# A change to a kernel

A Trainium2 kernel in Tile. Each change is traced through the code before it is run; then its result is given, and at the end why.

## The inputs

From the reference program:

~~~python
D_MODEL = 1024
BATCH = 1
SEQ = 512
DEPTH = 2
GRID_W = 64
CTX_LEN = 256
HEAD_DIM = 64
NA_HEADS = 8
NA_WIDTH = NA_HEADS * HEAD_DIM
WIN_R = 8
WIN_C = 16
GQA_Q_HEADS = 8
GQA_KV_HEADS = 2
GQA_GROUP = GQA_Q_HEADS // GQA_KV_HEADS
GQA_WIDTH = GQA_Q_HEADS * HEAD_DIM
GQA_KV_WIDTH = GQA_KV_HEADS * HEAD_DIM
Q_BLOCK = 128
ROPE_THETA = 10000.0
ROT_AXIS = HEAD_DIM // 2
EPS = 1e-6
SPLIT_SIZES = (NA_WIDTH, NA_WIDTH, GQA_KV_WIDTH, GQA_KV_WIDTH,
               NA_WIDTH, GQA_WIDTH, NA_WIDTH, GQA_WIDTH, D_MODEL, D_MODEL)
KV_COLS = 2 * NA_WIDTH + 2 * GQA_KV_WIDTH
IN_COLS = sum(SPLIT_SIZES)
kernel_name = "hybrid_na_gqa_prefix_dit"
_drawn_inputs = setup_inputs
def setup_inputs(seed: int = 0) -> dict:
    key = jax.random.key(seed)
    ks = jax.random.split(key, 16)
    f32 = jnp.float32
    nrm = lambda k, shape, s: jax.random.normal(k, shape, f32) * s
    return {
        "x": nrm(ks[0], (BATCH, SEQ, D_MODEL), 1.0),
        "c": nrm(ks[1], (BATCH, D_MODEL), 1.0),
        "ctx": nrm(ks[2], (BATCH, CTX_LEN, D_MODEL), 1.0),
        "c_ctx": nrm(ks[3], (D_MODEL,), 1.0),
        "w_ada": nrm(ks[4], (DEPTH, D_MODEL, 3 * D_MODEL), D_MODEL ** -0.5),
        "b_ada": nrm(ks[5], (DEPTH, 3 * D_MODEL), 0.02),
        "norm_g": 1.0 + nrm(ks[6], (DEPTH, D_MODEL), 0.05),
        "w_in": nrm(ks[7], (DEPTH, D_MODEL, IN_COLS), D_MODEL ** -0.5),
        "q_norm_a": 1.0 + nrm(ks[8], (DEPTH, HEAD_DIM), 0.05),
        "k_norm_a": 1.0 + nrm(ks[9], (DEPTH, HEAD_DIM), 0.05),
        "q_norm_b": 1.0 + nrm(ks[10], (DEPTH, HEAD_DIM), 0.05),
        "k_norm_b": 1.0 + nrm(ks[11], (DEPTH, HEAD_DIM), 0.05),
        "rpb": nrm(ks[12], (DEPTH, NA_HEADS, 2 * WIN_R - 1, 2 * WIN_C - 1), 0.1),
        "w_o_a": nrm(ks[13], (DEPTH, NA_WIDTH, D_MODEL), NA_WIDTH ** -0.5),
        "w_o_b": nrm(ks[14], (DEPTH, GQA_WIDTH, D_MODEL), GQA_WIDTH ** -0.5),
        "w_out": nrm(ks[15], (DEPTH, D_MODEL, D_MODEL), D_MODEL ** -0.5),
    }
def setup_inputs(seed=0):
    import zlib
    import numpy as np
    out = dict(_drawn_inputs(seed))
    spreads = {}
    factors = {'b_ada': 3.645,
     'norm_g': 3.98,
     'q_norm_a': 8.0,
     'k_norm_a': 8.0,
     'q_norm_b': 8.0,
     'k_norm_b': 8.0,
     'rpb': 8.0}
    for name, (base, spread) in spreads.items():
        noise = np.random.default_rng([zlib.crc32(name.encode()), seed]).standard_normal(out[name].shape)
        drawn = base * np.exp(spread * noise) if base else spread * noise
        out[name] = __import__('jax').numpy.asarray(drawn.astype(out[name].dtype))
    for name, factor in factors.items():
        out[name] = (out[name] * factor).astype(out[name].dtype)
    return out
~~~

## The kernel

This version passes the check below. Parts that the changes do not touch are left out, as marked.

~~~python
from contextlib import ExitStack
import concourse.bass as bass
import concourse.tile as tile
from concourse import mybir
from concourse._compat import with_exitstack
F32 = mybir.dt.float32
F32R = mybir.dt.float32r
AF = mybir.ActivationFunctionType
ALU = mybir.AluOpType
AX = mybir.AxisListType.X
DM = 1024
NLAT = 512
# ... lines 13 to 15 left out
GRID_W = 64
ROWS = 8
KT = DM // 128
# ... lines 19 to 25 stand in the diff
    return ap.bitcast(F32R)
# ... lines 27 to 34 stand in the diff
    cp = es.enter_context(tc.tile_pool(name="cp", bufs=1))
# ... lines 36 to 42 stand in the diff
        uid[0] += 1
# ... lines 44 to 64 stand in the diff
    xs1 = drp.tile([NLAT, DM], F32, name="xs1")
    def x_src(t):
# ... lines 67 to 94 stand in the diff
    G.memset(ones, 1.0)
    cth = stp.tile([16, 128], F32, name="cth")
    S.activation(cth, crow, AF.Tanh, scale=0.5)
    csl = stp.tile([16, 128], F32, name="csl")
# ... lines 99 to 115 stand in the diff
    def mod_finish(l, sums, k0, k1):
        for v in range(2):
            sh, sc = modc[:, l, v, k0:k1], modc[:, l, v, 8 + k0:8 + k1]
            V.tensor_tensor(sh, sums[:, 0, :, v], gcol[:, 16 * l + k0:16 * l + k1], ALU.add)
            V.tensor_tensor(sc, sums[:, 1, :, v], gcol[:, 16 * l + 8 + k0:16 * l + 8 + k1], ALU.add)
            V.tensor_scalar(sc, sc, 1.0, 32.0, ALU.add, ALU.mult)
            V.tensor_tensor(sc, sc, gcol[:, 32 + 8 * l + k0:32 + 8 * l + k1], ALU.mult)
    def ada_half(half, pool):
        row = pool.tile([4, 2, 512], F32, tag="row", name=nm("row"), bufs=1)
        for part in range(2):
            pt = psw()
            c0 = 1024 * part + 512 * half
            for k in range(KT):
                w = pool.tile([128, 512], F32, tag="rawx", name=nm("rawx"), bufs=8)
                nc.sync.dma_start(w, w_ada[0, 128 * k:128 * k + 128, c0:c0 + 512])
                hi = wp.tile([128, 512], F32R, tag="whi", name=nm("whi"))
                S.copy(hi, w)
                lo = wp.tile([128, 512], F32R, tag="wlo", name=nm("wlo"))
                (G if k % 3 == 2 else V).tensor_tensor(lo, w, F(hi), ALU.subtract)
# ... lines 135 to 141 stand in the diff
                            row[:, part, 128 * f:128 * f + 128], ident[0:4, 0:4])
        sums = pool.tile([128, 2, 4, 2], F32, tag="sums", name=nm("sums"))
        pv = pt.rearrange("p (a f v) -> p a f v", a=2, f=4)
        V.tensor_copy(sums, pv[:, :, :, 0:2])
        V.tensor_tensor(sums, sums, pv[:, :, :, 2:4], ALU.add)
        mod_finish(0, sums, 4 * half, 4 * half + 4)
    def ada_steps(l, col0, nv, pool, done):
        st = {}
        def step(k):
            if k == 0:
                st["a"] = [pool.tile([128, 512], F32, tag=f"acc{v}", name=nm("acc"), bufs=1) for v in range(nv)]
            w = pool.tile([128, 512], F32, tag="rawb", name=nm("rawb"), bufs=2)
            nc.sync.dma_start(w, w_ada[l, 128 * k:128 * k + 128, col0:col0 + 512])
            for v, a in enumerate(st["a"]):
                if k == 0:
                    V.tensor_scalar(a, w, scol[:, k, v:v + 1], None, ALU.mult)
                else:
                    V.scalar_tensor_tensor(a, w, scol[:, k, v:v + 1], a, ALU.mult, ALU.add)
            if k == KT - 1:
                done(st["a"])
        return [lambda k=k: step(k) for k in range(KT)]
    def ada_cols(l, pool):
        sums = cp.tile([128, 2, 8, 2], F32, name=nm("sums"), tag="sums")
# ... lines 165 to 171 stand in the diff
                                 ones[:, 0:1], start=True, stop=True)
                f0 = 4 * (ch % 2)
                V.tensor_copy(sums[:, ch // 2, f0:f0 + 4, :], pt.rearrange("p (f v) -> p f v", v=2))
                if ch == 3:
                    mod_finish(l, sums, 0, 8)
            res += ada_steps(l, 512 * ch, 2, pool, done)
        return res
    def ada_gate(l, pool, nv):
        gv = pool.tile([128, nv, DM], F32, tag="gate", name=nm("gate"), bufs=1)
        brow = pool.tile([128, DM], F32, tag="brow", name=nm("brow"), bufs=1)
        nc.sync.dma_start(brow, b_ada[l:l + 1, 2048:3072].to_broadcast([128, DM]))
        res = []
# ... lines 184 to 190 stand in the diff
                    V.tensor_scalar(g, g, 0.5, None, ALU.mult)
            res += ada_steps(l, 2048 + 512 * ch, nv, pool, done)
        return gv, res
    def rstd(ss, n, eps_n, w):
        a = sp.tile([128, 8], F32, tag="rsa", name=nm("rsa"))
        G.tensor_scalar(a[:, :w], ss, eps_n, None, ALU.add)
        b = sp.tile([128, 8], F32, tag="rsb", name=nm("rsb"))
        G.tensor_tensor(b[:, :w], a[:, :w], ehalf[:, :w], ALU.pow)
        return b[:, :w]
    def make_hx(l, t, xt, hx, pool):
        full = pool.tile([128, 8, 128], F32, tag="full", name=nm("full"), bufs=2)
# ... lines 202 to 213 stand in the diff
                kk = 4 * h + k
                S.activation(full[:, kk, :], pt[:, 128 * k:128 * k + 128], AF.Identity,
                             bias=modc[:, l, v, kk:kk + 1], scale=modc[:, l, v, 8 + kk:9 + kk])
            hi = hx[0][h].rearrange("p (k n) -> p k n", k=4)[:, :, 128 * t:128 * t + 128]
            lo = hx[1][h].rearrange("p (k n) -> p k n", k=4)[:, :, 128 * t:128 * t + 128]
# ... lines 219 to 233 stand in the diff
            (S.copy if h else V.tensor_copy)(d, pt.rearrange("p (k n) -> p k n", k=4))
    def start_mod(k, yT, hx):
        d = yT[k // 4].rearrange("p (k n) -> p k n", k=4)[:, k % 4, :]
        for v, (n0, n1) in enumerate(((0, 512), (512, 768))):
            V.tensor_scalar(d[:, n0:n1], d[:, n0:n1], modc[:, 0, v, 8 + k:9 + k], modc[:, 0, v, k:k + 1],
                            ALU.mult, ALU.add)
# ... lines 240 to 248 stand in the diff
            S.copy(hi[:, :n], raw[:, :n])
            lo = wp.tile([128, 512], F32R, tag="wlo", name=nm("wlo"))
            e = lo_eng(k)
            e.tensor_tensor(lo[:, :n], raw[:, :n], F(hi[:, :n]), ALU.subtract)
            res.append((hi, lo))
        return res
    pool_lo = lambda k: G
    mix_lo = lambda k: V if k % 2 == 1 else G
    def hx_k(hx, part, k):
        return hx[part][k // 4].rearrange("p (k n) -> p k n", k=4)[:, k % 4, :]
    def mm3(ps, lhs, rhs, first, last):
# ... lines 260 to 272 stand in the diff
        nk = len(w)
        for k in range(nk):
            hi, lo = a(0, k), a(1, k)
# ... lines 276 to 286 stand in the diff
        return rstd(ss[:, :nh], nh, HD * EPS, nh)
    def mul_heads(dst, ps, rs, nh):
        V.tensor_tensor(dst.rearrange("p (h d) -> p h d", d=64),
                        ps.rearrange("p (h d) -> p h d", d=64),
                        rs.unsqueeze(2).to_broadcast([128, nh, 64]), ALU.mult)
    def evac_na(dst):
        def f(t, ps):
            rs = head_rstd(ps, 8)
            mul_heads(dst[:, 512 * t:512 * t + 512], ps, rs, 8)
        return f
    def split_v(ps, hi, lo, hi_src=None):
        S.copy(R(hi), ps)
        V.tensor_tensor(R(lo), ps, hi, ALU.subtract)
    def evac_va(dsts):
        def f(t, ps):
            d = dsts[t // 3].rearrange("p (t n) -> p t n", t=3)[:, t % 3, :]
            d = d.rearrange("p (r q d) -> p r q d", q=4, d=64)
            s = ps.rearrange("p (r e d) -> p r e d", e=2, d=64)
            hi, lo = d[:, :, 0:4:3, :], d[:, :, 1:3, :]
            split_v(s, hi, lo)
# ... lines 307 to 332 stand in the diff
        grow = (gbc[:, 2 * l, :], gk8)
        with tc.tile_pool(name=f"rot{l}", bufs=1) as rp:
            cosn = rp.tile([128, 2, 4, 64], F32, name=nm("cosn"))
            nc.sync.dma_start(cosn, rope)
            for i in range(2):
# ... lines 338 to 353 stand in the diff
            tok_proj(w, 512, a_hx, t, evac_va(va))
            run(bg, per_bg)
        qa = big("qa")
        w = load_w(W, C_AQ, 512, KT, mix_lo)
        for t in range(qt):
            tok_proj(w, 512, a_hx, t, evac_na(qa))
# ... lines 360 to 366 stand in the diff
                st = {}
                def evac(f, n0, n1, ps):
                    d = dst.rearrange("p (f n) -> p f n", f=4)[:, f, n0:n1]
                    S.activation(d, ps, AF.Tanh, scale=0.5)
                    V.scalar_tensor_tensor(d, d, 1.0, ps, ALU.add, ALU.mult)
                def ld():
                    st["w"] = load_w(W, col0, 512, KT, pool_lo)
                res = [ld]
                for f in range(4):
                    for n0, n1 in spans:
                        res.append(lambda f=f, n0=n0, n1=n1: chan_proj(st["w"], f, a_hx, n0, n1, evac))
                return res
            def g_pieces(col0, dst):
                st = {}
# ... lines 381 to 383 left out
                def ld():
                    st["w"] = load_w(W, col0, 512, KT, pool_lo)
                res = [ld]
                for f in range(4):
# ... lines 388 to 399 stand in the diff
                    else:
                        T.transpose(pt[:, c0:c0 + 128], src, ident)
                hi = att["p"].tile([128, 512], F32R, tag="pth", name=nm("pth"))
                lo = att["p"].tile([128, 512], F32R, tag="ptl", name=nm("ptl"))
                S.copy(hi[:, n0:n1], pt[:, n0:n1])
                V.tensor_tensor(lo[:, n0:n1], pt[:, n0:n1], F(hi[:, n0:n1]), ALU.subtract)
                return hi, lo
# ... lines 407 to 413 stand in the diff
            def split_rows(src, hi, lo, g):
                if len(src.shape) == 3:
                    hi, lo = (a.rearrange("p (s n) -> p s n", n=64) for a in (hi, lo))
                if g is None:
                    S.copy(hi, src)
                    V.tensor_tensor(lo, src, F(hi), ALU.subtract)
                else:
                    S.activation(hi, src, AF.Copy, scale=g)
                    V.scalar_tensor_tensor(lo, src, g, F(hi), ALU.mult, ALU.subtract)
            def rows(a, half):
                return a[64 * half:64 * half + 64]
            def stage_k(ps, c0, c1, kh, kl, g):
# ... lines 426 to 429 left out
            def stage_q(ps, c0, c1, qs, g, half):
                for e in range(2):
                    gg = None if g is None else rows(g, e)
                    split_rows(rows(ps, e), rows(qs[e], half(e))[:, c0:c1], rows(qs[e], 1 - half(e))[:, c0:c1], gg)
            def k_tiles():
                kh = [att["p"].tile([128, 768], F32R, tag=f"kh{e}", name=nm("kh"), bufs=1) for e in range(2)]
                kl = [att["p"].tile([128, 768], F32R, tag=f"kl{e}", name=nm("kl"), bufs=1) for e in range(2)]
                for e in range(2):
                    V.tensor_scalar(rows(kl[e], 1 - e).rearrange("p (a b) -> p a b", b=128),
                                    rows(ones, 1 - e).unsqueeze(1).to_broadcast([64, 6, 128]),
                                    0.0, None, ALU.mult)
                return kh, kl
            def q_tiles():
                n = 768 if first else 512
# ... lines 444 to 450 stand in the diff
            def scores(ps, q, kh, kl, cuts):
                for c0, n, sl in cuts:
                    T.matmul(ps[:, c0:c0 + n], q, sl(kh), start=True, stop=False)
                    T.matmul(ps[:, c0:c0 + n], q, sl(kl), start=False, stop=True)
            def cut(a, b):
                return lambda k: k[:, a:b]
            def ctx_scores(q, kh, kl):
                pss = ps_score()
                for i in range(2):
                    scores(pss, q[:, 512 + 128 * i:640 + 128 * i], kh, kl,
                           [(256 * i, 256, cut(512, 768))])
                mx = sp.tile([128, 2], F32, tag="mx", name=nm("mx"), bufs=4)
                V.tensor_reduce(mx, pss.rearrange("p (i n) -> p i n", i=2), AX, ALU.max, negate=True)
                p = p_tile()
                r = sp.tile([128, 2], F32, tag="r", name=nm("r"), bufs=4)
                for i in range(2):
                    S.activation(p[:, 256 * i:256 * i + 256], pss[:, 256 * i:256 * i + 256], AF.Exp,
                                 bias=mx[:, i:i + 1], accum_out=r[:, i:i + 1])
                softmax_tail(p, 512, r, [(0, 256), (256, 512)])
                return p
            def ctx_values(p, vsl, dst, e):
# ... lines 472 to 478 stand in the diff
                head_out(po, e, dst)
# ... lines 480 to 494 stand in the diff
            bedg = att["p"].tile([128, 512], F32, tag="bedg", name=nm("bedg"), bufs=1)
            V.memset(bint[:, 256:512], 0.0)
# ... lines 497 to 499 left out
            def load_bias(h):
                nc.sync.dma_start(bint[:, 0:256], bias_int[l, h])
                for i in range(2):
                    nc.sync.dma_start(bedg[64 * i:64 * i + 64, 128 * i:128 * i + 128],
                                        bias_edge[l, h, 64 * i:64 * i + 64])
            def na_stage(j, kh, kl):
                qs = q_tiles()
                cs = slice(128 * j, 128 * j + 128)
# ... lines 508 to 521 stand in the diff
                return qs
            def na_scores(h, q, kh, kl):
                load_bias(h)
                ps_ = []
                for i in range(4):
                    pss = ps_score()
                    qi = q[:, 128 * i:128 * i + 128]
                    if i == 0:
                        scores(pss, qi, kh, kl, [(0, 128, cut(0, 128)), (128, 384, cut(384, 768))])
                    else:
                        o = 128 * (i - 1)
                        step = 512 - o
                        def sl(k, o=o, step=step):
                            a = k[:, o:o + 256]
                            return bass.AP(tensor=a.tensor, offset=a.offset,
                                           ap=[a.ap[0], [step, 2], [1, 256]])
                        for kk, b in ((kh, True), (kl, False)):
                            T.matmul(pss.rearrange("p (s n) -> p s n", s=2), qi, sl(kk), start=b, stop=not b)
                    p = p_tile()
                    mx = sp.tile([128, 2], F32, tag="mx", name=nm("mx"), bufs=4)
                    V.tensor_tensor_reduce(p[:, :512], pss, bedg if i == 0 else bint, -1.0, 3e38,
                                           ALU.add, ALU.min, mx[:, 0:1])
# ... lines 544 to 550 stand in the diff
                pe, p0, p1, p2 = ps_
                e = h % 2
# ... lines 553 to 559 stand in the diff
                        [(pe[:, c0:c0 + 128], None)]
                        + [(pp[:, c0:c0 + 128], 64 + 128 * i) for i, pp in enumerate((p0, p1, p2))])
                    T.matmul(po, vsl(4 + k), hi, start=k == 0, stop=False)
                    T.matmul(po, vsl(4 + k), lo, start=False, stop=False)
                hi, lo = transpose_split([(pe[:, 0:128], None), (p0[:, 0:128], 64), (p0[:, 128:256], 192),
                                          (p1[:, 0:128], 320)], 0, 448)
                for a in (hi, lo):
                    T.matmul(po[:, 0:192], vsl(0), a[:, 0:192], start=False, stop=False)
                    T.matmul(po[:, 64:320], vsl(1), a[:, 192:448], start=False, stop=False)
                hi, lo = transpose_split([(pe[:, 128:256], None), (p1[:, 128:256], 64), (p2[:, 0:128], 192),
# ... lines 570 to 576 left out
            def pipeline(fill, scores_of, values_of):
                per = -(-len(fill) // 8)
                prev = None
                for h in range(8):
                    st = scores_of(h)
# ... lines 582 to 589 left out
            def na_first(h):
# ... lines 591 to 595 left out
                return ps_, ctx_scores(q, akh[e], akl[e]) if first else None
            def values_of(dst, f):
                def g(h, st):
                    vsl = f(h, st[0])
                    if first:
                        e = h % 2
                        zv = dst.rearrange("p (f n) -> p f n", f=4)
                        ctx_values(st[1], vsl, zv[64 * e:64 * e + 64, h // 2, 512:768], e)
                return g
# ... lines 605 to 611 stand in the diff
                rs = head_rstd(ps[:, 0:128], 2)
                if t < 4:
# ... lines 614 to 618 left out
                S.copy(R(d[:, :, 0, :]), s)
                S.copy(R(d[:, :, 2, :]), s)
                V.tensor_tensor(R(d[:, :, 1, :]), s, d[:, :, 0, :], ALU.subtract)
            w = load_w(W, C_BKV, 256, KT, mix_lo)
            for t in range(6):
                tok_proj(w, 256, a_hx, t, evac_bkv)
            qb = big("qb")
            w = load_w(W, C_BQ, 512, KT, mix_lo)
            def evac_bq(t, ps):
# ... lines 628 to 631 left out
                else:
                    rope_heads(d, ps, rs, 8, gbc[:, 2 * l, :], None)
# ... lines 634 to 639 stand in the diff
            gkh, gkl = k_tiles()
            load_k(lambda t: kb[:, t, :], gkh, gkl, None)
            qv = qb.rearrange("p (t n) -> p t n", t=6)
            def gq_stage(j):
# ... lines 644 to 650 stand in the diff
                return qs
            def gq_scores(q, kh, kl):
                ps_ = []
                for i in range(4):
                    pss = ps_score(768)
                    scores(pss, q[:, 128 * i:128 * i + 128], kh, kl,
                           [(0, 512, cut(0, 512)), (512, 256, cut(512, 768))])
                    p = p_tile()
                    mx = sp.tile([128, 2], F32, tag="mx", name=nm("mx"), bufs=4)
# ... lines 660 to 673 stand in the diff
                    T.matmul(po, vsl(k), hi, start=k == 0, stop=False)
                    T.matmul(po, vsl(k), lo, start=False, stop=k == 5)
                zv = zb.rearrange("p (f n) -> p f n", f=4)
                head_out(po, e, zv[64 * e:64 * e + 64, h // 2, 0:512])
                return vsl
            def gq_first(h):
# ... lines 680 to 684 left out
                return ps_, ctx_scores(q, gkh[kv], gkl[kv]) if first else None
            run(fill, 1 + len(spans))
# ... lines 687 to 693 stand in the diff
            fill = g_pieces(C_GB, tgb[0]) + g_pieces(C_GA + 512, tga[1]) + g_pieces(C_GB + 512, tgb[1])
            per_bg = -(-len(bg) // len(fill))
            while fill:
                run(fill, 1)
                run(bg, per_bg)
            run(bg, len(bg))
            def hilo(src, name):
                hi, lo = big(name + "h"), big(name + "l")
                sv = src.rearrange("p (f n) -> p f n", f=4)
                hv = hi.rearrange("p (f n) -> p f n", f=4)
                lv = lo.rearrange("p (f n) -> p f n", f=4)
# ... lines 705 to 712 left out
            for half in range(2):
                ta = tga[half].rearrange("p (f n) -> p f n", f=4)
# ... lines 715 to 735 left out
            for t in range(nt):
                xt = xv[t // 3][:, t % 3, :]
# ... lines 738 to 740 left out
            for n in range(2):
                w = load_w(w_out[l], 512 * n, 512, KT, mix_lo)
                def evac_o(t, ps, n=n):
                    cs = slice(512 * n, 512 * n + 512)
                    t1 = mp.tile([128, 512], F32, tag="t1", name=nm("t1"), bufs=2)
                    V.tensor_tensor(t1, ps, gv[:, 0 if t < 4 else 1, cs], ALU.mult)
                    xt = xts[t]
                    V.tensor_tensor(xt[:, cs], xt[:, cs], t1, ALU.add)
                    if not first:
                        nc.sync.dma_start(o_lat[16 * t:16 * t + 16][:, :, cs], xt[:, cs])
# ... lines 751 to 786 stand in the diff
    inside = (du >= 0) & (du <= 15)
    ro = kr[None, :] - qr[:, None] + 7
    d['bias_int'] = np.where(inside, rpb[:, :, ro, np.where(inside, du, 0) + 7], np.float32(NEG))
    co = kc[None, :128] - qc[:, None] + 15
    co[64:] = kc[None, :128] - (qc[64:, None] - 8) + 7
    d['bias_edge'] = rpb[:, :, ro[:, :128], co]
    half = 16
    inv = (1.0 / (np.float32(10000.0) ** (np.arange(half, dtype=np.float32) / np.float32(half)))).astype(np.float32)
    tok = np.arange(NLAT)
    row, col = (tok % 8).astype(np.float32), (tok // 8).astype(np.float32)
# ... lines 797 to 806 left out
def kernel(**inputs):
# ... lines 808 to 815 left out
    for name in _INS:
        a = _np.ascontiguousarray(inputs[name])
        arrays[f"in_{name}_dram"] = a
        args.append(nc.dram_tensor(f"in_{name}_dram", a.shape, _mybir.dt.from_np(a.dtype), kind="ExternalInput").ap())
    for i, (shape, dtype) in enumerate(_OUTS):
        dt = _mybir.dt.from_np(_np.dtype(dtype))
        args.append(nc.dram_tensor(f"out_{i}_dram", shape, dt, kind="ExternalOutput").ap())
# ... lines 823 to 827 left out
~~~

## The check

Each version is built for the chip and then run in the instruction-level simulator with its race detector on. The run must end, and the outputs must be finite and agree with the reference within bounds. A version can fail by a data race, a semaphore race, a deadlock, NaN or inf, wrong values, a read of memory that it has not written, or a refusal by the build. The simulator fills memory that was never written with NaN and refuses most reads of bytes that still belong to an earlier tile. Tile gives a tile its slot at its first write; tiles of one tag take their slots in the order in which the code first writes them, while other ready work may be reordered; a deadlock over slots is found when the kernel is built.

## Change 1, to the kernel above

~~~diff
--- before.py
+++ after.py
@@ -19,7 +19,9 @@
 EPS = 1e-6
 NEG = -1.0e30
 NP_NA = 8
-NP_GQ = 8
+NP_GQ = 7
+NA_POOL = (1, 3)
+GQ_POOL = (3,)
 C_AK, C_AV, C_BKV, C_AQ, C_BQ, C_AZ, C_BZ, C_GA, C_GB = (
     0, 512, 1024, 1280, 1792, 2304, 2816, 3328, 4352)
 def R(ap):
@@ -27,8 +29,7 @@
 def F(ap):
     return ap.bitcast(F32)
 @with_exitstack
-def hybrid_kernel(es: ExitStack, tc, x, c, ctx, c_ctx, w_ada, b_ada, norm_g, w_in,
-                  q_norm_a, k_norm_a, q_norm_b, k_norm_b, w_o_a, w_o_b, w_out,
+def hybrid_kernel(es: ExitStack, tc, x, ctx, cvec, w_ada, b_ada, small, gvec, w_in, w_o_a, w_o_b, w_out,
                   bias_int, bias_edge, rope, ident_d, out):
     nc = tc.nc
     V, S, G, T = nc.vector, nc.scalar, nc.gpsimd, nc.tensor
@@ -36,7 +37,6 @@
     bigp = es.enter_context(tc.tile_pool(name="bigp", bufs=9))
     wp = es.enter_context(tc.tile_pool(name="wp", bufs=8))
     sp = es.enter_context(tc.tile_pool(name="sp", bufs=3))
-    ps_w = es.enter_context(tc.tile_pool(name="ps_w", bufs=3, space=bass.MemoryType.PSUM))
     drp = es.enter_context(tc.tile_pool(name="drp", bufs=1, space=bass.MemoryType.DRAM))
     uid = [0]
     def nm(s):
@@ -44,21 +44,18 @@
         return f"{s}_{uid[0]}"
     def big(name):
         return bigp.tile([128, 3072], F32, tag="big", name=nm(name))
-    px = [None, 0]
-    def open_px():
-        st = ExitStack()
-        px[0] = st.enter_context(tc.tile_pool(name=nm("px"), bufs=5, space=bass.MemoryType.PSUM))
-        def close():
-            st.close()
-            px[0] = None
-        return close
-    def psw(n=512):
-        px[1] += 1
-        if px[0] is not None and px[1] % 8 >= 3:
-            t = px[0].tile([128, 512], F32, tag="x", name=nm("psx"))
-        else:
-            t = ps_w.tile([128, 512], F32, tag="w", name=nm("psw"))
-        return t[:, :n]
+    pm = {}
+    es.callback(lambda: pm["es"].close())
+    def open_ps(**kinds):
+        if "es" in pm:
+            pm["es"].close()
+        pm["es"] = ExitStack()
+        for kind, (bufs, cols) in kinds.items():
+            pool = tc.tile_pool(name=nm("ps" + kind), bufs=bufs, space=bass.MemoryType.PSUM)
+            pm[kind] = (pm["es"].enter_context(pool), cols)
+    def psw(n=512, kind="w"):
+        pool, cols = pm[kind]
+        return pool.tile([128, cols], F32, tag=kind, name=nm("ps" + kind))[:, :n]
     x0, ctx0 = x[0], ctx[0]
     x_lat = x0.rearrange("(r c) d -> c r d", c=GRID_W)
     o_lat = out[0].rearrange("(r c) d -> c r d", c=GRID_W)
@@ -67,28 +64,25 @@
         if t < 4:
             return x_lat[16 * t:16 * t + 16]
         return ctx0[(t - 4) * 128:(t - 3) * 128, :]
-    close_px = open_px()
+    es_n = ExitStack()
+    open_ps(w=(5, 512), t=(3, 512))
     ident = cp.tile([128, 128], F32, name="ident")
     nc.sync.dma_start(ident, ident_d)
     st_es = ExitStack()
     stp = st_es.enter_context(tc.tile_pool(name="stp", bufs=1))
     crow = stp.tile([16, 128], F32, name="crow")
-    nc.sync.dma_start(crow[0:8], c[0].rearrange("(k p) -> k p", p=128))
-    nc.sync.dma_start(crow[8:16], c_ctx.rearrange("(k p) -> k p", p=128))
-    stg = stp.tile([56, 128], F32, name="stg")
-    for l in range(2):
-        nc.sync.dma_start(stg[16 * l:16 * l + 16], b_ada[l, 0:2048].rearrange("(k p) -> k p", p=128))
-        nc.sync.dma_start(stg[32 + 8 * l:40 + 8 * l], norm_g[l].rearrange("(k p) -> k p", p=128))
-        for i, gv in enumerate((q_norm_a, k_norm_a)):
-            r = 48 + 4 * l + 2 * i
-            nc.sync.dma_start(stg[r:r + 1, 0:64], gv[l:l + 1, :])
-            nc.sync.dma_start(stg[r:r + 1, 64:128], gv[l:l + 1, :])
-            nc.sync.dma_start(stg[r + 1:r + 2, 0:64], gv[l:l + 1, :])
-            nc.sync.dma_start(stg[r + 1:r + 2, 64:128], gv[l:l + 1, :])
+    nc.sync.dma_start(crow, cvec)
+    stg = stp.tile([52, 128], F32, name="stg")
+    nc.sync.dma_start(stg, small)
     gbc = cp.tile([128, 4, 64], F32, name="gbc")
-    for l in range(2):
-        for i, gv in enumerate((q_norm_b, k_norm_b)):
-            nc.sync.dma_start(gbc[:, 2 * l + i, :], gv[l:l + 1, :].to_broadcast([128, 64]))
+    hx0 = [[big("hx") for _ in range(2)] for _ in range(2)]
+    yT = [big("yT") for _ in range(2)]
+    xts0 = []
+    npool = es_n.enter_context(tc.tile_pool(name="nrm", bufs=2))
+    for t in range(6):
+        xt = npool.tile([128, DM], F32, tag="x", name=nm("x"), bufs=6)
+        nc.sync.dma_start(xt, x_src(t))
+        xts0.append(xt)
     ehalf = cp.tile([128, 8], F32, name="ehalf")
     G.memset(ehalf, -0.5)
     ones = cp.tile([128, 128], F32, name="ones")
@@ -99,17 +93,16 @@
     V.scalar_tensor_tensor(csl, cth, 1.0, crow, ALU.add, ALU.mult)
     V.tensor_scalar(csl, csl, 0.5, None, ALU.mult)
     scol = cp.tile([128, 8, 2], F32, name="scol")
-    pt = psw(16)
+    pt = psw(16, "t")
     T.transpose(pt, csl, ident[0:16, 0:16])
     V.tensor_copy(scol, pt.rearrange("p (v k) -> p k v", v=2))
     sc4 = cp.tile([128, 8, 4], F32R, name="sc4")
     V.tensor_copy(sc4[:, :, 0:2], scol)
     V.tensor_tensor(sc4[:, :, 2:4], scol, F(sc4[:, :, 0:2]), ALU.subtract)
-    gcol = cp.tile([128, 56], F32, name="gcol")
-    pt = psw(56)
-    T.transpose(pt, stg, ident[0:56, 0:56])
+    gcol = cp.tile([128, 52], F32, name="gcol")
+    pt = psw(52, "t")
+    T.transpose(pt, stg, ident[0:52, 0:52])
     V.tensor_copy(gcol, pt)
-    st_es.close()
     modc = cp.tile([128, 2, 2, 16], F32, name="modc")
     def raw_tile():
         return wp.tile([128, 512], F32, tag="raw", name=nm("raw"), bufs=3)
@@ -135,7 +128,7 @@
                 T.matmul(pt[0:4], sc4[:, k, :], hi, start=k == 0, stop=False)
                 T.matmul(pt[0:4], sc4[:, k, :], lo, start=False, stop=k == KT - 1)
             S.copy(row[:, part, :], pt[0:4])
-        pt = psw(32)
+        pt = psw(32, "t")
         for part in range(2):
             for f in range(4):
                 T.transpose(pt[:, 16 * part + 4 * f:16 * part + 4 * f + 4],
@@ -165,7 +158,7 @@
         res = []
         for ch in range(4):
             def done(accs, ch=ch):
-                pt = psw(8)
+                pt = psw(8, "t")
                 for v in range(2):
                     for f in range(4):
                         T.matmul(pt[:, 2 * f + v:2 * f + v + 1], accs[v][:, 128 * f:128 * f + 128],
@@ -184,7 +177,7 @@
         for ch in range(2):
             def done(accs, ch=ch):
                 for v in range(nv):
-                    pt = psw()
+                    pt = psw(512, "t")
                     T.matmul(pt, ones, accs[v], start=True, stop=True)
                     g = gv[:, v, 512 * ch:512 * ch + 512]
                     V.tensor_tensor(g, pt, brow[:, 512 * ch:512 * ch + 512], ALU.add)
@@ -202,12 +195,12 @@
         ss = sp.tile([128, 1], F32, tag="ss1", name=nm("ss1"))
         S.activation(full.rearrange("p a b -> p (a b)"), xt, AF.Square, accum_out=ss)
         rs = rstd(ss, 1, DM * EPS, 1)
-        y = xt
+        y = pool.tile([128, DM], F32, tag="y", name=nm("y"), bufs=1)
         V.tensor_scalar(y, xt, rs, None, ALU.mult)
         v = 0 if t < 4 else 1
         full = pool.tile([128, 8, 128], F32, tag="full", name=nm("full"), bufs=2)
         for h in range(2):
-            pt = psw()
+            pt = psw(512, "t")
             for k in range(4):
                 T.transpose(pt[:, 128 * k:128 * k + 128], y[:, 512 * h + 128 * k:512 * h + 128 * k + 128], ident)
             for k in range(4):
@@ -219,15 +212,14 @@
             V.tensor_copy(R(hi), full[:, 4 * h:4 * h + 4, :])
             V.tensor_tensor(R(lo), full[:, 4 * h:4 * h + 4, :], hi, ALU.subtract)
     def start_y(t, pool, yT):
-        xt = pool.tile([128, DM], F32, tag="x", name=nm("x"), bufs=6)
-        nc.sync.dma_start(xt, x_src(t))
+        xt = xts0[t]
         junk = pool.tile([128, DM], F32, tag="junk", name=nm("junk"), bufs=1)
         ss = sp.tile([128, 1], F32, tag="ss1", name=nm("ss1"))
         S.activation(junk, xt, AF.Square, accum_out=ss)
         rs = rstd(ss, 1, DM * EPS, 1)
         V.tensor_scalar(xt, xt, rs, None, ALU.mult)
         for h in range(2):
-            pt = psw()
+            pt = psw(512, "t")
             for k in range(4):
                 T.transpose(pt[:, 128 * k:128 * k + 128], xt[:, 512 * h + 128 * k:512 * h + 128 * k + 128], ident)
             d = yT[h].rearrange("p (k n) -> p k n", k=4)[:, :, 128 * t:128 * t + 128]
@@ -240,9 +232,9 @@
         hi, lo = hx_k(hx, 0, k), hx_k(hx, 1, k)
         S.copy(R(hi), d)
         (G if k % 3 == 2 else V).tensor_tensor(R(lo), d, hi, ALU.subtract)
-    def load_w(src, col0, n, nk, lo_eng):
+    def load_w(src, col0, n, nk, lo_eng, k0=0):
         res = []
-        for k in range(nk):
+        for k in range(k0, k0 + nk):
             raw = raw_tile()
             nc.sync.dma_start(raw[:, :n], src[128 * k:128 * k + 128, col0:col0 + n])
             hi = wp.tile([128, 512], F32R, tag="whi", name=nm("whi"))
@@ -260,13 +252,14 @@
         T.matmul(ps, lhs[0], rhs[0], start=first, stop=False)
         T.matmul(ps, lhs[0], rhs[1], start=False, stop=False)
         T.matmul(ps, lhs[1], rhs[0], start=False, stop=last)
+    def tok_mm(ps, w, n, a, t, k0, k1):
+        for k in range(k0, k1):
+            hi, lo = a(0, k), a(1, k)
+            mm3(ps, (R(hi[:, 128 * t:128 * t + 128]), R(lo[:, 128 * t:128 * t + 128])),
+                (w[k][0][:, :n], w[k][1][:, :n]), k == 0, k == KT - 1)
     def tok_proj(w, n, a, t, evac):
         ps = psw(n)
-        nk = len(w)
-        for k in range(nk):
-            hi, lo = a(0, k), a(1, k)
-            mm3(ps, (R(hi[:, 128 * t:128 * t + 128]), R(lo[:, 128 * t:128 * t + 128])),
-                (w[k][0][:, :n], w[k][1][:, :n]), k == 0, k == nk - 1)
+        tok_mm(ps, w, n, a, t, 0, KT)
         evac(t, ps)
     def chan_proj(w, f, a, n0, n1, evac):
         ps = psw(n1 - n0)
@@ -276,11 +269,12 @@
             mm3(ps, (w[k][0][:, 128 * f:128 * f + 128], w[k][1][:, 128 * f:128 * f + 128]),
                 (R(hi[:, n0:n1]), R(lo[:, n0:n1])), k == 0, k == nk - 1)
         evac(f, n0, n1, ps)
+    hp = {}
     def run(fill, n):
         for _ in range(min(n, len(fill))):
             fill.pop(0)()
     def head_rstd(ps, nh):
-        sq = sp.tile([128, 512], F32, tag="sq", name=nm("sq"), bufs=2)
+        sq = hp["p"].tile([128, 512], F32, tag="sq", name=nm("sq"), bufs=2)
         S.activation(sq[:, :64 * nh], ps, AF.Square)
         ss = sp.tile([128, 8], F32, tag="ss8", name=nm("ss8"))
         V.tensor_reduce(ss[:, :nh], sq[:, :64 * nh].rearrange("p (h d) -> p h d", d=64), AX, ALU.add)
@@ -307,26 +301,50 @@
         return f
     def rope_heads(dst, ps, rs, nh, ta, tb):
         n = 64 * nh
-        y = sp.tile([128, 512], F32, tag="sq", name=nm("ry"), bufs=2)
+        y = hp["p"].tile([128, 512], F32, tag="ry", name=nm("ry"), bufs=3)
         mul_heads(y[:, :n], ps, rs, nh)
         yv = y[:, :n].rearrange("p (h d) -> p h d", d=64)
         dv = dst.rearrange("p (h d) -> p h d", d=64)
-        G.tensor_tensor(dv, yv, ta.unsqueeze(1).to_broadcast([128, nh, 64]), ALU.mult)
+        V.tensor_tensor(dv, yv, ta.unsqueeze(1).to_broadcast([128, nh, 64]), ALU.mult)
         if tb is not None:
             G.tensor_tensor(yv, yv, tb.unsqueeze(1).to_broadcast([128, nh, 64]), ALU.mult)
             dg = dst.rearrange("p (g s j) -> p g s j", s=2, j=16)
             yg = y[:, :n].rearrange("p (g s j) -> p g s j", s=2, j=16)
             G.tensor_tensor(dg, dg, yg[:, :, ::-1, :], ALU.add)
-    def layer(l, hx, nxt):
+    def layer(l, hx, nxt, mid):
         first = l == 0
         ntok = NTOK if first else NLAT
         qt = 6 if first else 4
         a_hx = lambda part, k: hx_k(hx, part, k)
         spans = [(0, 512), (512, 768)] if first else [(0, 512)]
         W = w_in[l]
-        gq = gcol[:, 48 + 4 * l:49 + 4 * l]
+        gq = gcol[:, 48 + 2 * l:49 + 2 * l]
         gk = cp.tile([128, 1], F32, name=nm("gk"))
-        V.tensor_scalar(gk, gcol[:, 50 + 4 * l:51 + 4 * l], 8.0, None, ALU.mult)
+        V.tensor_scalar(gk, gcol[:, 49 + 2 * l:50 + 2 * l], 8.0, None, ALU.mult)
+        bgp_es = ExitStack()
+        ka = big("ka")
+        if first:
+            w = load_w(W, C_AK, 512, 4, mix_lo)
+            pss = []
+            for t in range(5):
+                pss.append(psw())
+                tok_mm(pss[t], w, 512, a_hx, t, 0, 4)
+            mid()
+            w += load_w(W, C_AK, 512, 4, mix_lo, 4)
+            hp["p"] = bgp_es.enter_context(tc.tile_pool(name=f"cp{l}", bufs=1))
+            ev = evac_na(ka)
+            for t in range(5):
+                tok_mm(pss[t], w, 512, a_hx, t, 4, 8)
+                ev(t, pss[t])
+            tok_proj(w, 512, a_hx, 5, ev)
+            bg = ada_cols(1, hp["p"])
+        else:
+            hp["p"] = bgp_es.enter_context(tc.tile_pool(name=f"cp{l}", bufs=1))
+            w = load_w(W, C_AK, 512, KT, mix_lo)
+            for t in range(6):
+                tok_proj(w, 512, a_hx, t, evac_na(ka))
+            bg = []
+        per_bg = -(-len(bg) // (6 + qt))
         tabs = cp.tile([128, 2, 2, 4, 64], F32, name="tabs", tag="tabs")
         gk8 = cp.tile([128, 64], F32, name="gk8", tag="gk8")
         G.tensor_scalar(gk8, gbc[:, 2 * l + 1, :], 8.0, None, ALU.mult)
@@ -338,16 +356,6 @@
                 for j in range(2):
                     G.tensor_tensor(tabs[:, i, j], cosn[:, j],
                                     grow[i].unsqueeze(1).to_broadcast([128, 4, 64]), ALU.mult)
-        bgp_es = ExitStack()
-        bg = []
-        if first:
-            bg = ada_cols(1, bgp_es.enter_context(tc.tile_pool(name="bgp", bufs=1)))
-        per_bg = -(-len(bg) // (12 + qt))
-        ka = big("ka")
-        w = load_w(W, C_AK, 512, KT, mix_lo)
-        for t in range(6):
-            tok_proj(w, 512, a_hx, t, evac_na(ka))
-            run(bg, per_bg)
         va = [big("va0"), big("va1")]
         w = load_w(W, C_AV, 512, KT, mix_lo)
         for t in range(6):
@@ -360,7 +368,6 @@
             run(bg, per_bg)
         run(bg, len(bg))
         bgp_es.close()
-        px_close[0]()
         att = {}
         if True:
             def z_pieces(col0, dst):
@@ -388,12 +395,17 @@
                     for n0, n1 in spans:
                         res.append(lambda f=f, n0=n0, n1=n1: chan_proj(st["w"], f, a_hx, n0, n1, evac))
                 return res
-            def softmax_tail(p, n, r, pieces):
+            def softmax_tail(p, n, r, pieces, eng=None):
                 V.reciprocal(r, r)
                 for i, (c0, c1) in enumerate(pieces):
-                    V.tensor_scalar(p[:, c0:c1], p[:, c0:c1], r[:, i:i + 1], 0.5, ALU.mult, ALU.mult)
+                    if eng is None:
+                        V.tensor_scalar(p[:, c0:c1], p[:, c0:c1], r[:, i:i + 1], 0.5, ALU.mult, ALU.mult)
+                    else:
+                        G.tensor_scalar(r[:, i:i + 1], r[:, i:i + 1], 0.5, None, ALU.mult)
+                        G.tensor_tensor(p[:, c0:c1], p[:, c0:c1],
+                                        r[:, i:i + 1].to_broadcast([128, c1 - c0]), ALU.mult)
             def transpose_split(blocks, n0=0, n1=512):
-                pt = psw()
+                pt = psw(512, "t")
                 for src, c0 in blocks:
                     if c0 is None:
                         T.transpose(pt.rearrange("p (s n) -> p s n", n=64)[:, 0:8:7, :], src, ident)
@@ -407,7 +419,7 @@
             def head_out(po, e, dst):
                 n = dst.shape[-1]
                 m, o = 64 * e, 64 * (1 - e)
-                t1 = sp.tile([128, 512], F32, tag="sq", name=nm("ho"), bufs=2)
+                t1 = att["p"].tile([128, 512], F32, tag="ho", name=nm("ho"), bufs=1)
                 S.copy(t1[m:m + 64, :n], po[o:o + 64, :n])
                 V.tensor_tensor(t1[m:m + 64, :n], po[m:m + 64, :n], t1[m:m + 64, :n], ALU.add)
                 G.tensor_tensor(dst, dst, t1[m:m + 64, :n], ALU.mult)
@@ -444,7 +456,7 @@
                 return [att["p"].tile([128, n], F32R, tag=f"qs{e}", name=nm("qs"), bufs=1) for e in range(2)]
             def load_k(src, kh, kl, g):
                 for t0, t1 in ((0, 4), (4, 6)):
-                    pt = psw(128 * (t1 - t0))
+                    pt = psw(128 * (t1 - t0), "t")
                     for t in range(t0, t1):
                         T.transpose(pt[:, 128 * (t - t0):128 * (t - t0) + 128], src(t), ident)
                     stage_k(pt, 128 * t0, 128 * t1, kh, kl, g)
@@ -472,7 +484,7 @@
                 hi, lo = transpose_split(
                     [(p[:, 256 * i + 128 * k:256 * i + 128 * k + 128], 256 * k + 128 * i)
                      for k in range(2) for i in range(2)])
-                po = psw(256)
+                po = psw(256, "v")
                 for k in range(2):
                     T.matmul(po, vsl(4 + k), hi[:, 256 * k:256 * k + 256], start=k == 0, stop=False)
                     T.matmul(po, vsl(4 + k), lo[:, 256 * k:256 * k + 256], start=False, stop=k == 1)
@@ -480,15 +492,14 @@
             def p_tile():
                 return att["p"].tile([128, att["w"]], F32, tag="p", name=nm("p"), bufs=att["np"])
             def ps_score(n=512):
-                return att["ps"].tile([128, max(512, att["psw"])], F32, tag="s", name=nm("pss"))[:, :n]
-            def open_att(name, width, n_p, n_s, w_s):
+                return psw(n, "s")
+            def open_att(name, width, n_p):
                 st = ExitStack()
                 att["p"] = st.enter_context(tc.tile_pool(name=name, bufs=2))
-                att["ps"] = st.enter_context(tc.tile_pool(name=name + "s", bufs=n_s, space=bass.MemoryType.PSUM))
-                att["pv"] = st.enter_context(tc.tile_pool(name=name + "v", bufs=1, space=bass.MemoryType.PSUM))
-                att["w"], att["np"], att["psw"] = width, n_p, w_s
+                att["w"], att["np"] = width, n_p
                 return st
-            na_es = open_att(f"na{l}", 512, NP_NA, 4, 512)
+            open_ps(w=(2, 512), t=(2, 512), s=(3, 512), v=(1, 512))
+            na_es = open_att(f"na{l}", 512, NP_NA)
             za = big("za")
             fill = z_pieces(C_AZ, za)
             bint = att["p"].tile([128, 512], F32, tag="bint", name=nm("bint"), bufs=1)
@@ -508,14 +519,14 @@
                 kv = ka.rearrange("p (t n) -> p t n", t=6)
                 qv = qa.rearrange("p (t n) -> p t n", t=6)
                 load_k(lambda t: kv[:, t, cs], kh, kl, gk)
-                pt = psw()
+                pt = psw(512, "t")
                 for t in range(4):
                     T.transpose(pt[:, 128 * t:128 * t + 128], qv[:, t, cs], ident)
                 stage_q(pt[:, 64:448], 128, 512, qs, gq, lambda e: e)
                 ends = pt.rearrange("p (s n) -> p s n", n=64)[:, 0:8:7, :]
                 stage_q(ends, 0, 128, qs, gq, lambda e: e)
                 if first:
-                    pt = psw(256)
+                    pt = psw(256, "t")
                     for t in range(2):
                         T.transpose(pt[:, 128 * t:128 * t + 128], qv[:, 4 + t, cs], ident)
                     stage_q(pt, 512, 768, qs, gq, lambda e: e)
@@ -544,7 +555,7 @@
                     r = sp.tile([128, 2], F32, tag="r", name=nm("r"), bufs=4)
                     S.activation(p[:, :512], p[:, :512], AF.Exp, bias=mx[:, 0:1], scale=-1.0,
                                  accum_out=r[:, 0:1])
-                    softmax_tail(p, 512, r[:, 0:1], [(0, 512)])
+                    softmax_tail(p, 512, r[:, 0:1], [(0, 512)], G if i in NA_POOL else None)
                     ps_.append(p)
                 return ps_
             def na_values(h, ps_):
@@ -553,7 +564,7 @@
                 def vsl(t):
                     d = va[t // 3].rearrange("p (t n) -> p t n", t=3)[:, t % 3, :]
                     return R(d[:, 128 * h:128 * h + 128])
-                po = att["pv"].tile([128, 512], F32, tag="v", name=nm("pv"))
+                po = psw(512, "v")
                 for k in range(2):
                     c0 = 256 + 128 * k
                     hi, lo = transpose_split(
@@ -605,7 +616,9 @@
             run(fill, 1 + len(spans))
             pipeline(fill, na_first, values_of(za, na_values))
             na_es.close()
-            gq_es = open_att(f"gq{l}", 768, NP_GQ, 2, 1024)
+            open_ps(w=(5, 512), t=(3, 512))
+            bp_es = ExitStack()
+            hp["p"] = bp_es.enter_context(tc.tile_pool(name=f"bp{l}", bufs=2))
             vb = big("vb")[:, 0:2304].rearrange("p (t h n) -> p t h n", t=6, h=2)
             kb = big("kb")[:, 0:768].rearrange("p (t n) -> p t n", t=6)
             def evac_bkv(t, ps):
@@ -634,6 +647,9 @@
             for t in range(qt):
                 tok_proj(w, 512, a_hx, t, evac_bq)
             zb = big("zb")
+            bp_es.close()
+            gq_es = open_att(f"gq{l}", 768, NP_GQ)
+            open_ps(w=(1, 512), t=(2, 512), s=(2, 1024), v=(1, 512))
             tga = [big("tga0"), None]
             tgb = [None, None]
             fill = z_pieces(C_BZ, zb) + g_pieces(C_GA, tga[0])
@@ -644,7 +660,7 @@
                 qs = q_tiles()
                 cs = slice(128 * j, 128 * j + 128)
                 for t0, t1 in ((0, 4), (4, 6)) if first else ((0, 4),):
-                    pt = psw(128 * (t1 - t0))
+                    pt = psw(128 * (t1 - t0), "t")
                     for t in range(t0, t1):
                         T.transpose(pt[:, 128 * (t - t0):128 * (t - t0) + 128], qv[:, t, cs], ident)
                     stage_q(pt, 128 * t0, 128 * t1, qs, None, lambda e: j // 2)
@@ -660,14 +676,14 @@
                     V.tensor_reduce(mx[:, 0:1], pss, AX, ALU.max, negate=True)
                     r = sp.tile([128, 2], F32, tag="r", name=nm("r"), bufs=4)
                     S.activation(p, pss, AF.Exp, bias=mx[:, 0:1], accum_out=r[:, 0:1])
-                    softmax_tail(p, 768, r[:, 0:1], [(0, 768)])
+                    softmax_tail(p, 768, r[:, 0:1], [(0, 768)], G if i in GQ_POOL else None)
                     ps_.append(p)
                 return ps_
             def gq_values(h, ps_):
                 e, kv = h % 2, h // 4
                 def vsl(t):
                     return R(vb[:, t, kv, 64 * e:64 * e + 128])
-                po = att["pv"].tile([128, 512], F32, tag="v", name=nm("pv"))
+                po = psw(512, "v")
                 for k in range(6):
                     hi, lo = transpose_split([(pp[:, 128 * k:128 * k + 128], 128 * i)
                                               for i, pp in enumerate(ps_)])
@@ -687,7 +703,7 @@
             pipeline(fill, gq_first, values_of(zb, gq_values))
             gq_es.close()
         with tc.tile_pool(name=f"mrg{l}", bufs=1) as mp:
-            px_close[0] = open_px()
+            open_ps(w=(5, 512), t=(3, 512))
             extra = lambda name: mp.tile([128, 3072], F32, tag="extra", name=nm(name))
             gv, bg = ada_gate(l, mp, 2 if first else 1)
             tgb[0], tga[1], tgb[1] = big("tgb0"), big("tga1"), extra("tgb1")
@@ -751,36 +767,42 @@
                     elif n == 1:
                         if t < 4:
                             nc.sync.dma_start(xs1[128 * t:128 * t + 128, :], xt)
-                        make_hx(1, t, xt, nxt(), mp)
+                        late.append(lambda: make_hx(1, t, xt, nxt(), mp))
+                late = []
                 for t in range(nt):
                     tok_proj(w, 512, a_m, t, evac_o)
-            if not first:
-                px_close[0]()
-    hx0 = [[big("hx") for _ in range(2)] for _ in range(2)]
-    yT = [big("yT") for _ in range(2)]
-    with tc.tile_pool(name="nrm", bufs=2) as npool:
-        for t in range(6):
-            start_y(t, npool, yT)
-        for half in range(2):
-            ada_half(half, npool)
-            for k in range(4):
-                start_mod(4 * half + k, yT, hx0)
-    px_close = [close_px]
+                    run(late, len(late) - 1)
+                run(late, len(late))
+    for t in range(6):
+        start_y(t, npool, yT)
+    ada_half(0, npool)
+    for k in range(4):
+        start_mod(k, yT, hx0)
+    def second_half():
+        ada_half(1, npool)
+        nc.sync.dma_start(gbc, gvec.to_broadcast([128, 256]))
+        for k in range(4, 8):
+            start_mod(k, yT, hx0)
+        es_n.close()
+        st_es.close()
     hx1 = []
     def nxt():
         if not hx1:
             hx1.extend([[big("hx") for _ in range(2)] for _ in range(2)])
         return hx1
-    layer(0, hx0, nxt)
-    layer(1, hx1, None)
-_INS = ['x', 'c', 'ctx', 'c_ctx', 'w_ada', 'b_ada', 'norm_g', 'w_in', 'q_norm_a', 'k_norm_a',
-        'q_norm_b', 'k_norm_b', 'w_o_a', 'w_o_b', 'w_out', 'bias_int', 'bias_edge',
-        'rope', 'ident']
+    layer(0, hx0, nxt, second_half)
+    layer(1, hx1, None, None)
+_INS = ['x', 'ctx', 'cvec', 'w_ada', 'b_ada', 'small', 'gvec', 'w_in', 'w_o_a', 'w_o_b', 'w_out',
+        'bias_int', 'bias_edge', 'rope', 'ident']
 _OUTS = [((1, 512, 1024), 'float32')]
 def _layout(inputs):
     import numpy as np
     d = {k: np.asarray(v) for k, v in inputs.items()}
     rpb = d.pop('rpb')
+    d['cvec'] = np.concatenate([d['c'].reshape(8, 128), d['c_ctx'].reshape(8, 128)])
+    norms = [np.concatenate([d[n][l], d[n][l]])[None] for l in range(2) for n in ('q_norm_a', 'k_norm_a')]
+    d['small'] = np.concatenate([d['b_ada'][:, :2048].reshape(32, 128), d['norm_g'].reshape(16, 128)] + norms)
+    d['gvec'] = np.concatenate([d[n][l] for l in range(2) for n in ('q_norm_b', 'k_norm_b')])[None]
     qc, qr = np.arange(128) // 8, np.arange(128) % 8
     kc, kr = np.arange(256) // 8, np.arange(256) % 8
     du = kc[None, :] - qc[:, None]
~~~

### Trace

1. Hunks in diff order.
   - Constants: `NP_GQ` 8→7, `NA_POOL`, `GQ_POOL`; new input names.
   - PSUM: `ps_w` and `px` go; `open_ps` makes pools by kind, and `psw(n, kind="w")` takes tag `kind`.
   - Start: `open_ps(w=(5, 512), t=(3, 512))`; inputs `cvec`, `small`, `gvec`; `hx0`, `yT` and the `x` tiles move up; `st_es` stays open.
   - Small PSUM users (`scol`, `gcol`, transposes, `load_k`) move to kind `t`; `gcol` becomes 52 wide.
   - `make_hx` gets its own `y`; `start_y` uses `xts0`.
   - `load_w` gets `k0`; `tok_mm` splits the K loop.
   - `head_rstd` and `rope_heads` take scratch from `hp["p"]`; `head_out` takes it from `att["p"]`.
   - `layer` runs five half-projections, then `mid()`, then the remaining halves.
   - Softmax tail optionally on GpSimd; attention PSUM by kinds `s`, `v`, `w`, `t`.
   - `bp{l}` pool; `late` list for `make_hx`; `second_half`; `_layout` packing.

2. PSUM banks per phase. Start, B projections and merge: 5 + 3 = 8 one-bank tiles. NA: 2 + 2 + 3 + 1 = 8. GQ: `s=(2, 1024)` is 4 KiB, two banks each, so 1 + 2 + 4 + 1 = 8. The Trainium skill's PSUM page gives 8 banks of 2 KiB per partition, so all four fit. `open_ps` closes the former stack before it enters the next, so two sets never add up.

3. Packed inputs. `small` has 32 + 16 + 4 = 52 rows. Rows 0–31 are b_ada, 16 per layer; rows 32–47 are norm_g, 8 per layer, matching `32 + 8 * l`; rows 48–51 are q0, k0, q1, k1. `gq` reads `48 + 2 * l`, `gk` reads `49 + 2 * l`: right. `gvec` is [1, 256] in the order q0, k0, q1, k1, matching `gbc[:, 2 * l + i]`. Its DMA puts a [128, 256] view into [128, 4, 64], 256 elements per partition on both sides; `x_src` into `xt` also differs in rank only.

4. SBUF space while `stp` and `nrm` are both open, per partition in bytes.
   - `bigp` 9 × 12288 = 110592.
   - `wp` 16384 + 16384 + 6144 = 38912.
   - `cp` about 7300 (tabs 4096, gbc 1024, ident and ones 512 each, the rest small).
   - `sp` about 640, now without `sq`.
   - `stp` 4 × 512 = 2048.
   - `nrm`: x 24576, junk 4096, row 4096, rawx 8 × 2048 = 16384, sums 128, giving 49280.
   - Total about 208770, against about 208 KiB. It fits by about 4 KiB.
   Pool order is also sound: `stp` opens, then `nrm`; `es_n.close()` precedes `st_es.close()`, and `cp0` opens only after `mid()`.

5. The `w` slots at the start, by hand. `ada_half(0, npool)` takes `pt = psw()` twice (part 0, part 1), each drained by `S.copy(row[:, part, :], pt[0:4])`. These two slots come back, since nothing later touches the tiles. Transposes of `start_y` and the `pt = psw(32, "t")` use tag `t` and do not count here. Before `layer(0, ...)`, five `w` slots can all become free.

6. Next, in `layer` with `first` true:
   `for t in range(5): pss.append(psw()); tok_mm(pss[t], w, 512, a_hx, t, 0, 4)`.
   t=0 first writes tile A, t=1 B, t=2 C, t=3 D, t=4 E, all kind `w`. Each gets k=0..3 with `start` at k=0 and no closing matmul, because `last` is `k == KT - 1`, that is k=7. All five tiles have later accessors: `tok_mm(pss[t], w, 512, a_hx, t, 4, 8)` and `ev(t, pss[t])`. So none of A–E can be released before its evacuation.

7. Then `mid()` runs `second_half`, whose first call is `ada_half(1, npool)`. Does it use tag `w`? Its hunk alters only `pt = psw(32)` into `psw(32, "t")`; the line inside `for part in range(2)` is still `pt = psw()`, default `kind="w"`. Its matmuls into `pt[0:4]` are the first write to a sixth live `w` tile, F. The pool has five bufs.

8. Can one of A–E be freed without F? Freeing A needs `tok_mm(pss[0], ..., 4, 8)`, which reads `hx_k(hx, part, k)` for k=4..7. Those are columns of `hx0[part][1]`, written by `start_mod(k, yT, hx0)` for k=4..7 inside `second_half`. `start_mod` reads `modc[:, 0, v, 8 + k:9 + k]` for k=4..7, written by `mod_finish(0, sums, 4, 8)` at the end of `ada_half(1)`. `sums` comes from `row`, and `row` from `S.copy(row[:, part, :], pt[0:4])`, that is from F. B–E need the same k=4..7. The cycle is closed: F waits for a slot of A–E, each of which waits for F.

9. Could reordering rescue it? F could be written before E only if first writes of one tag changed order. Tile takes slots of one tag in the order in which the code writes them, so E precedes F. E's first write depends on `hx0[*][0]` (k=0..3, done by `start_mod(0..3)`) and `load_w(..., 4, mix_lo)`: all obtainable, so the five slots do fill. The other free resources do not help, because tag `t` has its own three slots. The weight tiles also fit: four `whi`/`wlo` of eight are read by the half-projections, and `ada_half` then reuses the rest in turn.

10. Remaining places, briefly.
   - `late` closures capture each call's own `t` and `xt`; `late = []` stands before the calls.
   - `softmax_tail` on GpSimd touches `p` and `r` in SBUF only, so the skill's bar on that engine's access to PSUM is kept.
   - `rope_heads` on Vector reads SBUF `y`, written by `mul_heads` just before.
   - `head_out` scratch lies in `att["p"]`, open at every use shown.
   - `NP_GQ` = 7 rests on the left-out lines of `pipeline`; no verdict from it.

11. Forecast. The five held `w` accumulators against `psw()` in `ada_half(1)` form a slot cycle that no schedule avoids, and the build finds slot deadlocks before any simulation. No space or operand refusal was found ahead of it. The expected first failure is a deadlock at build.

Verdict before the run: it deadlocks (chance of passing: 4 in 100).

### Result

The version deadlocked.

~~~text
DeadlockException: Deadlock detected!
Tile gk8_7850 (needed by I-7851, InstTensorScalarPtr from kernel.py::350) is waiting for a slot of tag 'gk8' (without tag= or offset=, a tile's tag is its name) of pool 'cp' (bufs=1); all of that tag's slots are held by gk8_849.
Tile raw_187_699 (needed by I-700, InstDMACopy from kernel.py::239) is waiting for a slot of tag 'raw' of pool 'wp' (bufs=3); all of that tag's slots are held by raw_178_681, raw_181_687, raw_184_693.
Tile whi_140_545 (needed by I-546, InstTensorCopy from kernel.py::125) is waiting for a slot of tag 'whi' of pool 'wp' (bufs=8); all of that tag's slots are held by whi_109_422, whi_112_428, whi_115_434, whi_118_440, whi_128_513, whi_131_521, whi_134_529, whi_137_537.
Tile rawx_164_609 (needed by I-610, InstDMACopy from kernel.py::123) is waiting for a slot of tag 'rawx' of pool 'nrm' (bufs=8); all of that tag's slots are held by rawx_139_543, rawx_142_551, rawx_145_559, rawx_148_567, rawx_152_577, rawx_155_585, rawx_158_593, rawx_161_601.
Tile psw_126_510 (needed by I-517, InstMatmult from kernel.py::128) is waiting for a slot of tag 'w' of pool 'psw_1' (bufs=5); all of that tag's slots are held by psw_120_444, psw_121_457, psw_122_470, psw_123_483, psw_124_496.
If the tiles on a line above must be live at the same time, raise bufs= for their tag or give some of them another tag.
  line 845, in kernel: with _tile.TileContext(nc, schedule_with_timeline_sim=True) as tc:
~~~

## Trying a fix

Steps 7 and 8 hold: `psw_126` is the `pt = psw()` of `ada_half(1)`, and `psw_120` to `psw_124` are the five open accumulators holding pool `psw_1`'s `w` slots. The `whi`, `rawx`, `raw` and `gk8` lines follow from it. Kind `t` has slots to spare for `pt`.

~~~diff
--- before.py
+++ after.py
@@ -117,5 +117,5 @@
         row = pool.tile([4, 2, 512], F32, tag="row", name=nm("row"), bufs=1)
         for part in range(2):
-            pt = psw()
+            pt = psw(512, "t")
             c0 = 1024 * part + 512 * half
             for k in range(KT):
~~~

Every earlier `t` tile is evacuated without needing `ada_half(1)`, so `pt` gets one of three slots and the modulation completes. PSUM stays at eight banks, SBUF is unchanged. Four `whi` tiles remain held until the sixth projection, but four others rotate through `ada_half` and then take the second weight half. The main risk is a later fault hidden by the deadlock, such as the seven `p` slots against left-out `pipeline` lines, or a race around the moved pools. Chance of passing: 84 in 100.

The patched version passed the check.

The patched version passed in the simulator, not on a chip. The run confirms that moving this request to `t` cures the cycle for the check and that the deadlock hid no second fault that the check finds. It did not test each hunk alone. All five half-projections and the late second half stay; the products in `ada_half` now share three `t` slots with the transposes. By the same count, opening four accumulators before `mid()` would leave one `w` slot for `ada_half(1)`, at the price of one early half-projection; that was not run.

## Why change 1 failed

The rule is stated with the check: tiles of one tag take their slots in the order in which the code writes them, and Tile finds a deadlock over slots while building. The code supplies the dependency back to the open accumulators.

Before the change, both calls of `ada_half` and every `start_mod` came before `layer(0, hx0, nxt)`, and `tok_proj` finished each accumulator in one go. No projection was open while `ada_half` asked for a tile.

On a chip. The build stops while the instructions are being ordered, so no program exists and nothing reaches a chip.

The trace in hindsight. Steps 6 to 8 decided it and hold: five held accumulators, a sixth request inside `mid()`, and the dependency back through `modc` and `hx0`. Step 9's argument that the five slots do fill matches the holders named for `w`.

Recounted: bank sums of 8 in each phase, 52 rows in `small`, about 208770 bytes against about 208 KiB. One slip stands in step 2: it says "all four fit", but it names five phases; its sums hold.

Step 10 rested on left-out lines for `NP_GQ`, and said so. The deadlock did not test `late`, the GpSimd softmax tail or `NP_GQ`; the patched version keeps all three and passes the check. The trace named no second fault, and none showed.

To carry over. When a change keeps tiles live across a call, as the open accumulators are here, count the live tiles of their tag plus the most tiles of that tag that the call itself must hold at one time, and compare the sum with `bufs`. If the sum is larger, check whether releasing the live tiles needs what the call produces.
